# A change to a kernel

A Trainium2 kernel in raw Bass. Each change is traced through the code before it is run; then its result is given, and at the end why.

## The inputs

From the reference program:

~~~python
D_MODEL = 1024
BATCH = 1
SEQ = 512
DEPTH = 2
GRID_W = 64
CTX_LEN = 256
N_MOD = 9
D_FF = 2816
MACARON = 0.5
A_HEADS = 8
QK_NOPE = 64
QK_ROPE = 32
V_DIM = 64
Q_RANK = 384
KV_RANK = 256
A_WIDTH = A_HEADS * V_DIM
ATTN_SCALE = 1.0 / math.sqrt(QK_NOPE + QK_ROPE)
ROPE_BASE = 10000.0
Q_BLOCK = 128
CHUNK = 128
B_GROUPS = 4
B_GROUP_CH = 128
B_WIDTH = B_GROUPS * B_GROUP_CH
OFF_KV = Q_RANK
OFF_KR = Q_RANK + KV_RANK
OFF_B = OFF_KR + QK_ROPE
IN_E = OFF_B + 2 * B_WIDTH
CONV_W = 31
LN_EPS = 1e-5
RMS_EPS = 1e-6
ALPHA = (2 * DEPTH) ** 0.25
BETA = (8 * DEPTH) ** -0.25
N_EVEN = (DEPTH + 1) // 2
N_ODD = DEPTH // 2
_first_inputs = first_inputs
_narrow_inputs = first_inputs
DEPTH_2 = 1
GLA_HEADS = 4
GLA_DK = 128
GLA_DV = 128
GLA_RANK = 16
GLA_TAU = 16.0
GLA_CHUNK = 16
DIL_PATTERNS = ((128, 1), (512, 4), (2048, 16))
DIL_GROUPS = 3
DIL_HEADS = 4
DIL_DH = 128
DIL_BLOCK = 128
N_GROUPS = 4
EXPERTS_PER_GROUP = 8
N_EXPERTS = N_GROUPS * EXPERTS_PER_GROUP
TOP_K = 2
def setup_inputs(seed=0):
    out = dict(first_inputs(seed))
    for name, value in second_inputs(seed + 1).items():
        if name != "x":
            out[name + "_2"] = value
    return out
def setup_inputs(seed=0):
    import zlib
    import numpy as np
    out = dict(_drawn_inputs(seed))
    spreads = {}
    factors = {'gla_out_norm_g_2': 3.579,
     'dil_q_norm_g_2': 8.0,
     'dil_k_norm_g_2': 8.0,
     'b_branch_gate_2': 8.0,
     'b_router_group_2': 6.793,
     'b_router_expert_2': 6.36,
     'norm2_g_2': 2.827}
    for name, (base, spread) in spreads.items():
        noise = np.random.default_rng([zlib.crc32(name.encode()), seed]).standard_normal(out[name].shape)
        drawn = base * np.exp(spread * noise) if base else spread * noise
        out[name] = jnp.asarray(drawn.astype(out[name].dtype))
    for name, factor in factors.items():
        out[name] = (out[name] * factor).astype(out[name].dtype)
    return out
~~~

## The kernel

This version passes the check below. Parts that the changes do not touch are left out, as marked.

~~~python
import math
from contextlib import ExitStack
import concourse.bass as bass
from concourse import mybir
P = 128
ACT = mybir.ActivationFunctionType
ALU = mybir.AluOpType
AXX = mybir.AxisListType.X
F32 = mybir.dt.float32
F32R = mybir.dt.float32r
U32 = mybir.dt.uint32
I32 = mybir.dt.int32
D = 1024
KD = D // P
S = 512
# ... lines 16 to 23 left out
LN_EPS = 1e-5
# ... lines 25 to 33 left out
GH = 4
# ... lines 35 to 37 left out
GROUPS = 3
# ... lines 39 to 44 left out
BLOCK = 32
# ... lines 46 to 178 left out
def plan_weights(k):
    a, w = k.a, k.weights
    def first_mod(view, kk):
        shift, scale = (rows_of(a["w_mod"][0])[:, :, D * x + kk * P:D * x + (kk + 1) * P] for x in range(2))
        return wide(view[:, D:2 * D], P), scale, wide(view[:, 0:D], P), shift, k.shifts[kk % SLOTS]
    def first_gate(view, kk):
        return wide(view, D, 2), rows_of(a["w_mod"][0])[:, kk:kk + 2, 2 * D:3 * D]
# ... lines 186 to 204 left out
    def first_plan():
# ... lines 206 to 212 left out
        def rest(view, i, r):
            what, x = loads[r]
            if what == "unit":
                gate, up = (w13[:, :, at + x * P:at + (x + 1) * P] for at in (0, FF))
                return wide(view[:, D:2 * D], P), up, wide(view[:, 0:D], P), gate, k.shifts[(len(HEAD_LOADS) + r) % SLOTS]
# ... lines 218 to 223 left out
            if x == 2 * LAST_GROUP:
                return wide(view, D, 2), w2[:, 2 * x:2 * x + 2, :]
# ... lines 226 to 244 left out
    def pw(view, i, r):
        at = (1 - r % 2) * D + (r // 2) * 256 + i * 512
# ... lines 247 to 258 left out
    def merge(view, i, r):
        if r < 2 and i or r >= 2 and not i:
            return wide(view), rows_of(a["w_branch_gate_2"][0])[:, :, span(i * 256 + D * (r % 2), 256)]
# ... lines 262 to 278 left out
def idle_products(k, pe, bank, n):
    for _ in range(n):
        pe.matmul(bank[:, 0:P], k.ident[:], k.ones[:], start=True, stop=True)
# ... lines 282 to 290 left out
class ColumnSums:
# ... lines 292 to 294 left out
    def dve(self, dve, acc, q, done):
        conds = self.conds
        for x in range(conds):
            dve.transpose(self.spare[:, x, :], acc[:, x, :]).then_inc(self.s_turn, 1)
# ... lines 299 to 351 left out
def first_stage(k, name, segments, extra):
# ... lines 353 to 364 left out
    with ExitStack() as st:
        sb = lambda n, shape, dt: st.enter_context(nc.sbuf_tensor(f"{name}_{n}", shape, dt))
        with ExitStack() as late:
            spare = [late.enter_context(nc.sbuf_tensor(f"{name}_tiles{x}", [P, KD, T], F32)) for x in range(2)]
# ... lines 369 to 375 left out
        with ExitStack() as early:
            rows = early.enter_context(nc.sbuf_tensor(f"{name}_token_rows", [P, NT, D], F32))
# ... lines 378 to 388 left out
        acc, turned = room[:, 0:512], room[:, 512:1024]
# ... lines 390 to 417 left out
        half = lambda r: k.PS[r // 2][:, 512 * (r % 2):512 * (r % 2) + 512]
# ... lines 419 to 431 left out
        def raw_of(n):
# ... lines 433 to 440 left out
            if g == LAST_GROUP:
                return wide(W.slot(place("w2", 2 * g)), D, 2)[:, :, m * P:(m + 1) * P]
# ... lines 443 to 491 left out
        def _(pool):
            pool.memset(k.ones[:], 1.0).then_inc(s_clear, 1)
# ... lines 494 to 940 left out
        def _(dve):
# ... lines 942 to 999 left out
            def modulation(j, first_row, last_row):
                for kk in range(first_row, last_row):
# ... lines 1002 to 1007 left out
                    if kk == 0:
                        ins = dve.tensor_scalar(acc, row, k.cond[:, 0, kk:kk + 1], None, ALU.mult)
                    else:
                        dve.wait_ge(s_acc, KD * j + kk)
                        ins = dve.scalar_tensor_tensor(acc, row, k.cond[:, 0, kk:kk + 1], acc, ALU.mult, ALU.add)
                    ins.then_inc(s_acc, 1)
                if last_row == KD:
# ... lines 1015 to 1017 left out
                    dve.transpose(turned, acc).then_inc(s_mturn, 1)
# ... lines 1019 to 1165 left out
STEPS = dict(added=KD, summed=KD - 1, mean=1, centred=KD, squared=KD, acc=KD - 1, var=1, rs=1, root=2, scaled=KD, hi=KD, lo=KD, tiles=KD)
# ... lines 1167 to 1172 left out
class Boundary:
    def __init__(self, k, st, name, ledger, columns, bufs, operand, keeps=True, **changed):
# ... lines 1175 to 1177 left out
        self.R, self.ssq, self.sq, self.z = bufs
# ... lines 1179 to 1183 left out
        self.idle = dict(mean=0, var=0, lo=(0, 0))
# ... lines 1185 to 1187 left out
    def wait(self, eng, what, n, u):
        eng.wait_ge(self.ledger.sem[what][u], self.base[what] + n)
    def inc(self, ins, what, u):
        ins.then_inc(self.ledger.sem[what][u], 1)
# ... lines 1192 to 1195 left out
    def bank(self, u, m):
        r = 4 * u + m % 3
        return self.k.PS[r // 2][:, 512 * (r % 2):512 * (r % 2) + HALF]
    def sums(self, u):
        x = self.k.PS[2 * u + 1]
        return x[:, 512:512 + HALF], x[:, 512 + HALF:1024]
    def x(self, u, kk):
        return self.source[:, kk, HALF * u:HALF * u + HALF]
    def half(self, u):
        return slice(HALF * u, HALF * u + HALF)
    def pe_mean(self, pe, u):
# ... lines 1207 to 1210 left out
        self.inc(pe.matmul(self.sums(u)[0], self.k.ones[:], self.k.x_sum[:, self.half(u)], start=True, stop=True), "mean", u)
    def pe_var(self, pe, u):
        if u == 0:
            idle_products(self.k, pe, self.bank(u, 0), self.idle["var"])
        self.wait(pe, "acc", KD - 1, u)
        self.inc(pe.matmul(self.sums(u)[1], self.k.ones[:], self.ssq, start=True, stop=True), "var", u)
    def act_square(self, act, u, kk):
        self.wait(act, "centred", kk + 1, u)
        if u and kk == 0:
            self.wait(act, "acc", KD - 1, 0)
        self.inc(act.activation(self.sq[:, kk, :], self.x(u, kk), ACT.Square), "squared", u)
    def act_root(self, act, u, nth=0):
        R = self.R[:, self.half(u)]
        self.wait(act, "rs", nth + 1, u)
        self.inc(act.activation(R, R, ACT.Ln), "root", u)
        self.wait(act, "root", 2 * nth + 1, u)
        self.inc(act.activation(R, R, ACT.Exp, scale=-0.5), "root", u)
    def act_hi(self, act, u, kk):
# ... lines 1229 to 1231 left out
        self.inc(act.activation(self.h_hi[:, kk, self.half(u)], self.z[:, kk % 4, :], ACT.Identity, bias=self.B[:, kk:kk + 1]), "hi", u)
    def dve_last_sum(self, dve, u, order):
# ... lines 1234 to 1236 left out
        self.inc(dve.tensor_tensor(total, total, self.x(u, order[KD - 1]), ALU.add), "summed", u)
    def dve_centre(self, dve, u, kk):
        if kk == 0:
            self.wait(dve, "mean", 1, u)
            self.wait_added(dve, KD, u)
        self.inc(dve.scalar_tensor_tensor(self.x(u, kk), self.sums(u)[0], -1.0 / D, self.x(u, kk), ALU.mult, ALU.add), "centred", u)
    def dve_square_sum(self, dve, u, kk):
        self.wait(dve, "squared", kk + 1, u)
        if kk > 1:
            self.wait(dve, "acc", kk - 1, u)
        self.inc(dve.tensor_tensor(self.ssq, self.sq[:, 0, :] if kk == 1 else self.ssq, self.sq[:, kk, :], ALU.add), "acc", u)
    def dve_rs(self, dve, u):
        self.wait(dve, "var", 1, u)
        self.inc(dve.tensor_scalar(self.R[:, self.half(u)], self.sums(u)[1], 1.0 / D, LN_EPS, ALU.mult, ALU.add), "rs", u)
# ... lines 1251 to 1255 left out
    def dve_scale(self, dve, u, kk):
# ... lines 1257 to 1260 left out
        self.inc(dve.scalar_tensor_tensor(self.z[:, kk % 4, :], self.x(u, kk), self.A[:, kk:kk + 1], self.R[:, self.half(u)],
                                          ALU.mult, ALU.mult), "scaled", u)
    def dve_lo(self, dve, u, kk):
        self.wait(dve, "hi", kk + 1, u)
        at = self.half(u)
        self.inc(dve.scalar_tensor_tensor(self.h_lo[:, kk, at], self.z[:, kk % 4, :], self.B[:, kk:kk + 1], self.h_hi[:, kk, at].bitcast(F32),
                                          ALU.add, ALU.subtract), "lo", u)
    def pool_sum(self, pool, u, order, j):
# ... lines 1269 to 1272 left out
        self.inc(pool.tensor_tensor(total, self.x(u, order[0]) if j == 1 else total, self.x(u, order[j]), ALU.add), "summed", u)
    def dve_rescale(self, dve, kk):
        if kk == 0:
            self.wait(dve, "scaled", KD, 1)
        dve.scalar_tensor_tensor(self.k.X[:, kk, 0:S], self.k.X[:, kk, 0:S], self.AG[:, kk:kk + 1], self.R[:],
# ... lines 1278 to 1281 left out
    def pool_rescale(self, pool, kk):
        if kk == 0:
            self.wait(pool, "scaled", KD, 1)
        pool.tensor_tensor(self.k.X[:, kk, 0:S], self.k.X[:, kk, 0:S], self.R[:], ALU.mult).then_inc(self.ledger.rescaled, 1)
    def act_keep(self, act, kk):
        act.wait_ge(self.ledger.rescaled, self.kept_before + kk + 1)
        act.activation(self.k.X[:, kk, 0:S], self.k.X[:, kk, 0:S], ACT.Identity, scale=self.AG[:, kk:kk + 1],
                       bias=self.AB[:, kk:kk + 1]).then_inc(self.ledger.kept, 1)
    def wait_kept(self, eng):
        eng.wait_ge(self.ledger.kept, self.kept_before + KD)
class Modulated(Boundary):
    def __init__(self, k, st, name, ledger, l, idx, ln, bufs, operand, bias=None):
        super().__init__(k, st, name, ledger, [k.col[:, COLUMN[n] + ln:COLUMN[n] + ln + KD] for n in ("ln_g", "ln_b")], bufs, operand)
        self.mod, self.idx, self.bias = k.mod[l], idx, bias
    def columns(self, dve):
        link = lambda ins: chained(dve, self.ledger.chain, self.ledger.n, ins)
        j = 24 * self.idx
        shift, scale = self.mod[:, 0, j:j + 8], self.mod[:, 0, j + 8:j + 16]
        dve.tensor_tensor(self.A[:], self.gain, scale, ALU.mult)
        link(dve.tensor_tensor(self.B[:], self.shift, scale, ALU.mult))
        dve.tensor_tensor(self.B[:], self.B[:], shift, ALU.add)
        dve.tensor_scalar(self.AG[:], self.gain, ALPHA, None, ALU.mult)
        link(dve.tensor_scalar(self.AB[:], self.shift, ALPHA, None, ALU.mult))
        if self.bias is not None:
# ... lines 1306 to 1311 stand in the diff
        self.source = self.finished = None
    def wait_added(self, eng, n, u):
        eng.wait_ge(self.finished, n)
    def variance(self, u):
        return self.k.PS[3][:, 0:HALF] if u == 0 else self.sums(u)[1]
    def pe_var(self, pe, u):
        if u:
            return super().pe_var(pe, u)
        for kk in range(KD):
            self.wait(pe, "squared", kk + 1, u)
            ins = pe.matmul(self.variance(u), self.k.ones[:], self.sq[:, kk, :], start=kk == 0, stop=kk == KD - 1)
            self.inc(ins, "var" if kk == KD - 1 else "acc", u)
    def act_square(self, act, u, kk):
        self.wait(act, "centred", kk + 1, u)
        if u and kk == 0:
            self.wait(act, "var", 1, 0)
        self.inc(act.activation(self.sq[:, kk, :], self.x(u, kk), ACT.Square), "squared", u)
    def dve_rs(self, dve, u):
        self.wait(dve, "var", 1, u)
        self.inc(dve.tensor_scalar(self.R[:, self.half(u)], self.variance(u), 1.0 / D, LN_EPS, ALU.mult, ALU.add), "rs", u)
    def columns(self, dve):
        dve.sem_inc(self.ledger.cols, 1)
    def dve_scale(self, dve, u, kk):
# ... lines 1335 to 1337 left out
        self.inc(dve.tensor_tensor(self.z[:, kk % 4, :], self.x(u, kk), self.R[:, self.half(u)], ALU.mult), "scaled", u)
    def act_hi(self, act, u, kk):
# ... lines 1340 to 1342 left out
        self.inc(act.activation(z, z, ACT.Silu, **of), "hi", u)
    def dve_lo(self, dve, u, kk):
        self.wait(dve, "hi", kk + 1, u)
        at = self.half(u)
        self.inc(dve.tensor_tensor(self.h_lo[:, kk, at], self.z[:, kk % 4, :], self.h_hi[:, kk, at].bitcast(F32), ALU.subtract), "lo", u)
class Twice(Boundary):
    def __init__(self, k, st, name, ledger, columns, second_gain, bufs, operand):
        super().__init__(k, st, name, ledger, columns, bufs, operand, squared=2 * KD, var=2, rs=2, root=4, scaled=2 * KD)
# ... lines 1351 to 1353 left out
    def dve_normal(self, dve, u, kk):
        if kk == 0:
            self.wait(dve, "root", 2, u)
        self.inc(dve.scalar_tensor_tensor(self.x(u, kk), self.x(u, kk), self.gain[:, kk:kk + 1], self.R[:, self.half(u)],
                                          ALU.mult, ALU.mult), "scaled", u)
    def act_square(self, act, u, kk):
        if u and kk == 0:
            self.wait(act, "var", 2, 0)
        self.wait(act, "centred", kk + 1, u)
        self.inc(act.activation(self.sq[:, kk, :], self.x(u, kk), ACT.Square), "squared", u)
    def act_square_again(self, act, u, kk):
        if kk == 0:
            self.wait(act, "acc", KD - 1, u)
        self.wait(act, "scaled", kk + 1, u)
        self.inc(act.activation(self.sq[:, kk, :], self.x(u, kk), ACT.Square, bias=self.shift[:, kk:kk + 1]), "squared", u)
    def pe_var_again(self, pe, u):
        for kk in range(KD):
            self.wait(pe, "squared", KD + kk + 1, u)
            ins = pe.matmul(self.sums(u)[0], self.k.ones[:], self.sq[:, kk, :], start=kk == 0, stop=kk == KD - 1)
        self.inc(ins, "var", u)
    def dve_rs_again(self, dve, u):
        self.wait(dve, "var", 2, u)
        self.inc(dve.tensor_scalar(self.R[:, self.half(u)], self.sums(u)[0], 1.0 / D, RMS_EPS, ALU.mult, ALU.add), "rs", u)
    def dve_scale(self, dve, u, kk):
# ... lines 1378 to 1380 left out
        self.inc(dve.scalar_tensor_tensor(self.z[:, kk % 4, :], self.x(u, kk), self.shift[:, kk:kk + 1], self.R[:, self.half(u)],
                                          ALU.add, ALU.mult), "scaled", u)
    def act_hi(self, act, u, kk):
        self.wait(act, "scaled", KD + kk + 1, u)
        self.inc(act.activation(self.h_hi[:, kk, self.half(u)], self.z[:, kk % 4, :], ACT.Copy, scale=self.second_gain(kk)), "hi", u)
    def dve_lo(self, dve, u, kk):
        self.wait(dve, "hi", kk + 1, u)
        at = self.half(u)
        self.inc(dve.scalar_tensor_tensor(self.h_lo[:, kk, at], self.z[:, kk % 4, :], self.second_gain(kk), self.h_hi[:, kk, at].bitcast(F32),
# ... lines 1390 to 1392 left out
        for kk in range(KD):
            dve.tensor_scalar(self.k.X[:, kk, 0:S], self.k.X[:, kk, 0:S], self.shift[:, kk:kk + 1], None, ALU.add).then_inc(self.ledger.kept, 1)
        self.wait_kept(dve)
HALF = S // 2
TAIL = (3, 0, 1, 2)
ORDER = ((0, 1, 2, 3), (1, 2, 3, 0))
class Opening:
    def region(self, w, c):
        return w[:, SLOT * (c % 2):SLOT * (c % 2) + SLOT]
    def pe_head(self, pe, nb, during):
        k = self.k
        for u in range(2):
            for c in range(2):
# ... lines 1406 to 1411 left out
                for kk in range(KD):
                    nb.wait(pe, "lo", kk + 1, u)
                    for b in range(2):
                        bank = k.PS[2 * c + b][:, 512 * u:512 * u + HALF]
                        ins = split_product(pe, bank, hi[:, kk, b * P:(b + 1) * P], lo[:, kk, b * P:(b + 1) * P],
                                            self.h_hi[:, kk, at], self.h_lo[:, kk, at], [(0, HALF)], kk == 0, kk == KD - 1)
# ... lines 1418 to 1420 left out
class Ffn(Opening):
    def __init__(self, k, st, name, l, s, idx, extra, bufs, base, partial=None):
        self.k, self.idx, self.extra, self.base, self.mod = k, idx, extra, base, k.mod[l]
        self.h_hi, self.h_lo, self.f_hi, self.f_lo, self.w_hi, self.w_lo, self.tmp, self.acc = bufs
# ... lines 1425 to 1435 left out
        if extra:
            self.sums = ColumnSums(k, sem, partial, 1, self.acc[:, 1:2, :])
# ... lines 1438 to 1459 left out
    def pe_columns(self, pe):
        first, chunks = 2 * self.extra.first, (FGS + 1) * self.A
        self.sums.pe(pe, self.cols[:, first:first + 2 * chunks, 0:1].rearrange("p m w -> p w m"), chunks, self.s_col)
# ... lines 1463 to 1469 left out
        bank = (Y if c >= n else U if c % 2 else G)
# ... lines 1471 to 1505 left out
    def pe_tail(self, pe, nb, during):
        pe.wait_ge(self.s_silu, FGS * FG + FREST)
        for u in range(2):
            for j, t in enumerate(ORDER[u]):
                pe.wait_ge(self.s_lo, FGS * CH + (FREST + t + 1))
                hi, lo = (wide(self.tail_region(w, t), 256, FREST) for w in (self.w_hi, self.w_lo))
                for b in range(2):
# ... lines 1513 to 1516 left out
                    for kk in range(FREST):
                        if u == 0 and x == 0:
                            pe.wait_ge(self.s_flo, FGS * FG + (kk + 1))
                        ins = split_product(pe, nb.bank(u, x), hi[:, kk, b * P:(b + 1) * P], lo[:, kk, b * P:(b + 1) * P],
                                            self.f_hi[:, kk, nb.half(u)], self.f_lo[:, kk, nb.half(u)], [(0, HALF)], kk == 0, kk == FREST - 1)
                        if kk == FREST - 1:
                            nb.inc(ins, "tiles", u)
# ... lines 1524 to 1594 left out
    def dve_modulation(self, dve, i, n, c):
        before = sum(extras_of(n, self.extra)[:c])
        for q in range(before, before + extras_of(n, self.extra)[c]):
# ... lines 1598 to 1600 left out
            out = self.acc[:, 0, :]
# ... lines 1602 to 1609 left out
            self.sums.dve(dve, self.acc[:, 0:1, :], i * self.A + q, i * self.A + q)
# ... lines 1611 to 1635 left out
def by_bank(bank):
    return bank[:].rearrange("p (u t) -> p u t", u=2)[:, :, 0:HALF]
def split_halves(x):
    return x.rearrange("p (u t) -> p u t", u=2)
class Projection:
# ... lines 1641 to 1655 left out
    def bank(self, nb, u, x):
        return self.k.PS[0][:, 512 * x + HALF * u:512 * x + HALF * u + HALF] if x < 2 else nb.bank(u, x)
# ... lines 1658 to 1677 left out
    def pe_first(self, pe, nb):
        hi, lo = (wide(self.region(w, 0)) for w in (self.w_hi, self.w_lo))
        for kk in range(KD):
            pe.wait_ge(self.s_lo, kk * self.PIECES // KD + 1)
            pe.wait_ge(self.s_xlo, kk + 1)
            for x in range(2):
# ... lines 1684 to 1690 left out
                for u in range(2):
                    nb.inc(pe.matmul(self.bank(nb, u, x), w_lo, self.x_hi[:, kk, nb.half(u)], start=False, stop=u == 1), "tiles", u)
    def pe_rest(self, pe, nb, during):
        for u in range(2):
            for x in range(2, KD):
# ... lines 1696 to 1702 left out
                for kk in range(KD):
                    ins = split_product(pe, nb.bank(u, x), hi[:, kk, b * P:(b + 1) * P], lo[:, kk, b * P:(b + 1) * P],
                                        self.x_hi[:, kk, nb.half(u)], self.x_lo[:, kk, nb.half(u)], [(0, HALF)], kk == 0, kk == KD - 1)
                    if kk == KD - 1:
                        nb.inc(ins, "tiles", u)
                    during(u, x, kk)
class Convolution(Opening):
    def __init__(self, k, st, name, bufs, base, Y, out, tmp, shifted, taps, columns):
# ... lines 1711 to 1716 left out
        self.s_spread, self.s_diag, self.s_tap, self.s_acc, self.s_out = (
            sem("tap_columns"), sem("diagonals"), sem("taps"), sem("sums"), sem("convolved"))
# ... lines 1719 to 1784 left out
    def pool_taps(self, pool, m):
# ... lines 1786 to 1791 left out
        ones = self.k.fold[:].unsqueeze(1).unsqueeze(1).broadcast_to([P, STACK, n, BLOCK])
        taps = self.columns[:, m, :, 0:n].unsqueeze(3).broadcast_to([P, STACK, n, BLOCK])
        pool.tensor_tensor(out, ones, taps, ALU.mult).then_inc(self.s_diag, 1)
# ... lines 1795 to 1836 left out
        for kk in range(0, 4):
# ... lines 1838 to 1841 left out
        for kk in range(4, 8):
# ... lines 1843 to 1891 left out
class Halves:
# ... lines 1893 to 1914 left out
    def pe_half(self, pe, before, nb, u, during):
        for j, c in enumerate(self.ORDER[u]):
            pe.wait_ge(self.s_lo[c], 1)
            hi, lo = (wide(self.region(part, c)) for part in range(2))
            def step(b, kk):
                x = 2 * j + b
                ins = split_product(pe, nb.bank(u, x), hi[:, kk, b * P:(b + 1) * P], lo[:, kk, b * P:(b + 1) * P],
                                    self.h_hi[:, kk, nb.half(u)], self.h_lo[:, kk, nb.half(u)], [(0, HALF)], kk == 0, kk == KD - 1)
                if kk == KD - 1:
                    nb.inc(ins, "tiles", u)
# ... lines 1925 to 1961 left out
def centre_and_square(dve, nb, u, during=lambda kk: None):
    for kk in range(KD):
        nb.dve_centre(dve, u, kk)
        if kk >= 2:
            nb.dve_square_sum(dve, u, kk - 1)
        during(kk)
    nb.dve_square_sum(dve, u, KD - 1)
def scale_and_split(dve, nb, u, during=lambda kk: None):
    nb.dve_scale(dve, u, 0)
    for kk in range(KD):
        if kk + 1 < KD:
            nb.dve_scale(dve, u, kk + 1)
        nb.dve_lo(dve, u, kk)
        during(kk)
class Crossing:
    def __init__(self, nb, gate, order, bank, following, first=0, done=None, free=(4, 6), sums=(3, 4, 1), adds=None):
        self.nb, self.gate, self.order, self.bank, self.following, self.first = nb, gate, order, bank, following, first
        self.done, self.free = first if done is None else done, free
        self.mean_at, self.var_tile, self.var_at = sums
        self.adds = adds or dict(mean=[0], centre={4: [1]}, var=[2, 3], sweep={0: [4], 1: [5], 2: [6], 4: [7]})
    def pe_in_tail(self, pe, u, x, kk):
        if (u, x, kk) == (1, self.first, self.mean_at):
            self.nb.pe_mean(pe, 0)
        if (u, x, kk) == (1, self.var_tile, self.var_at):
            self.nb.pe_var(pe, 0)
    def pe_head(self, pe):
# ... lines 1988 to 1994 stand in the diff
        for u in range(2):
            for j in range(1, KD - 1):
                self.nb.pool_sum(pool, u, self.order[u], j)
    def pool_keeps(self, pool):
        for kk in range(KD):
            self.nb.pool_keep(pool, kk)
    def pool(self, pool):
        self.pool_sums(pool)
        self.pool_keeps(pool)
    def act(self, act):
        nb, following = self.nb, self.following
        act.preload_act_table_set(LOG_EXP)
        for kk in range(KD):
            nb.act_square(act, 0, kk)
        nb.wait(act, "tiles", self.free[0], 1)
        following.act_hi(act, 0, 0, FG)
        nb.act_root(act, 0)
        for kk in range(KD):
            nb.act_hi(act, 0, kk)
# ... lines 2014 to 2016 left out
        for kk in range(KD):
            nb.act_square(act, 1, kk)
        nb.act_root(act, 1)
        for kk in range(KD):
            nb.act_hi(act, 1, kk)
    def dve_add(self, dve, u, x):
        nb, m = self.nb, self.order[u][x]
        for v in range(2) if x < self.first else (u,):
            nb.wait(dve, "tiles", x + 1, v)
        nb.inc(dve.scalar_tensor_tensor(nb.x(u, m), self.bank(u, x), self.gate(m), nb.x(u, m), ALU.mult, ALU.add), "added", u)
    def second(self, dve, xs):
        for x in xs:
            self.dve_add(dve, 1, x)
            if x == KD - 1:
                self.nb.dve_last_sum(dve, 1, self.order[1])
    def dve_first_half(self, dve, prepare):
        for x in range(self.done, 4):
            self.dve_add(dve, 0, x)
        prepare()
        for x in range(max(4, self.done), KD):
            self.dve_add(dve, 0, x)
        self.nb.dve_last_sum(dve, 0, self.order[0])
        self.second(dve, self.adds["mean"])
        centre_and_square(dve, self.nb, 0, lambda kk: self.second(dve, self.adds["centre"].get(kk, ())))
        self.second(dve, self.adds["var"])
        self.nb.dve_rs(dve, 0)
        self.following.dve_lo(dve, 0, 0, FG)
    def dve(self, dve, prepare=lambda: None):
        self.dve_first_half(dve, prepare)
# ... lines 2046 to 2052 stand in the diff
        if c in (2, 3, 4, 5):
            self.nb.dve_rescale(dve, 2 * (c - 2))
            self.nb.dve_rescale(dve, 2 * (c - 2) + 1)
        if c == FG:
            self.nb.wait_kept(dve)
class CrossingTwice(Crossing):
    def pe_head(self, pe):
        nb = self.nb
        nb.pe_var_again(pe, 0)
        nb.pe_mean(pe, 1)
        def during(u, c, kk):
            if (u, c, kk) == (0, 1, 1):
                nb.pe_var(pe, 1)
            if (u, c, kk) == (0, 1, KD - 1):
                nb.pe_var_again(pe, 1)
        self.following.pe_head(pe, nb, during)
    def act(self, act):
        nb, following = self.nb, self.following
        act.preload_act_table_set(LOG_EXP)
        for kk in range(KD):
# ... lines 2073 to 2076 left out
        for kk in range(KD):
# ... lines 2078 to 2081 left out
        for kk in range(KD):
# ... lines 2083 to 2085 left out
        for kk in range(KD):
            nb.act_square_again(act, 1, kk)
        nb.act_root(act, 1, 1)
        for kk in range(KD):
            nb.act_hi(act, 1, kk)
    def dve(self, dve, prepare=lambda: None):
        nb, following = self.nb, self.following
        self.dve_first_half(dve, prepare)
        for kk in range(KD):
# ... lines 2095 to 2098 left out
        for kk in range(4):
            nb.dve_centre(dve, 1, kk)
        following.dve_lo(dve, 0, 1, FG)
        def squares(kk):
            if kk + 4 < KD:
                nb.dve_centre(dve, 1, kk + 4)
# ... lines 2105 to 2107 left out
        nb.dve_rs(dve, 1)
        for kk in range(KD):
# ... lines 2110 to 2112 left out
class Activation(Crossing):
    def __init__(self, nb, following, after):
        self.nb, self.following, self.after, self.order = nb, following, after, [list(range(KD))] * 2
    def pe_means(self, pe):
        self.nb.pe_mean(pe, 0)
        self.nb.pe_mean(pe, 1)
        self.nb.pe_var(pe, 0)
    def pe_first_half(self, pe):
        def during(u, x, kk):
            if (u, x, kk) == (0, 4, 5):
                self.nb.pe_var(pe, 1)
# ... lines 2124 to 2131 left out
        nb = self.nb
        act.preload_act_table_set(LOG_EXP)
        for kk in range(KD):
# ... lines 2135 to 2137 left out
        for kk in range(KD):
# ... lines 2139 to 2141 left out
        for kk in range(KD):
# ... lines 2143 to 2146 left out
        for kk in range(KD):
            nb.act_hi(act, 1, kk)
    def dve(self, dve):
        nb, after = self.nb, self.after
        nb.dve_last_sum(dve, 0, self.order[0])
        nb.dve_last_sum(dve, 1, self.order[1])
        for kk in range(KD):
            nb.dve_centre(dve, 0, kk)
        nb.dve_rs(dve, 0)
# ... lines 2156 to 2160 left out
        centre_and_square(dve, nb, 1, early({3: (0, 1), 7: (2,)}))
        nb.dve_rs(dve, 1)
# ... lines 2163 to 2165 left out
STACK = P // BLOCK
# ... lines 2167 to 2170 left out
def trunk(k, room, operand, gates):
    nc, W = k.nc, k.weights
    with ExitStack() as st:
# ... lines 2174 to 2177 left out
        tmp, acc = sb("swiglu", [P, 2, S]), sb("modulation_acc", [P, 4, 256])
        partials = [acc[:, 2 + i:3 + i, 0:2 * (FGS + 1) * e.count * (P // BLOCK)].rearrange("p x (m b) -> p x m b", b=P // BLOCK)
                    for i, e in enumerate((MOD_IN_F01, MOD_IN_F10))]
        norm_bufs = sb("rstd", [P, S]), k.x_sum[:, S:S + HALF], k.X[:, :, S:S + HALF], sb("scaled", [P, 4, HALF])
# ... lines 2182 to 2192 left out
        for n in (n01, n02, n10):
            n.idle["var"] = 6
        n10.idle["lo"] = (4, 0)
        cn.idle["lo"] = (20, 0)
        n11.idle.update(mean=5, lo=(4, 0))
# ... lines 2198 to 2207 left out
        acc_row = acc[:].rearrange("p a b -> p (a b)")
# ... lines 2209 to 2211 left out
        bufs = (h_hi, h_lo, f_hi, f_lo, w_hi, w_lo, tmp, acc)
# ... lines 2213 to 2216 left out
        conv = base(Convolution(k, st, "c_in", in_bufs, at[-1], room[:].rearrange("p (k t) -> p k t", k=KD), conv_out, tmp,
                                shifted, k.X[:, :, S:S + HALF], columns))
# ... lines 2219 to 2225 left out
        to_one = Crossing(n01, gate(0, 1), by_m, lambda u, x: out.bank(n01, u, x), one, first=2, sums=(4, 4, 6),
                          adds=dict(mean=[], centre={4: [2]}, var=[3], sweep={0: [4], 1: [5], 2: [6], 4: [7]}))
        to_two = Crossing(n02, gate(0, 2), by_tail, n02.bank, two)
        to_conv = Crossing(n10, gate(1, 0), by_tail, n10.bank, conv)
        to_three = Crossing(n11, gate(1, 1), back.order, n11.bank, three, done=6, free=(2, 4), sums=(3, 3, 1),
                            adds=dict(mean=[], centre={5: [0, 1]}, var=[2], sweep={0: [3], 2: [4], 5: [5], 7: [6]}, late=[7]))
        to_back = Activation(cn, back, to_three)
        to_last = CrossingTwice(n12, gate(1, 2), by_tail, n12.bank, last,
                                adds=dict(mean=[0], centre={4: [1]}, var=[2, 3], sweep={1: [4], 3: [5], 6: [6]}, late=[7]))
# ... lines 2235 to 2357 left out
    before = k.X[:, 0, 0:T] if m == 1 else k.x_sum[:, 0:T]
# ... lines 2359 to 2362 left out
class InputNorm:
    def __init__(self, k, st, segments, z, squares, idx):
        sb = lambda n, shape: st.enter_context(k.nc.sbuf_tensor(f"n00_{n}", shape, F32))
        self.k, self.segments, self.z, self.idx = k, segments, z, idx
        self.sq, self.ssq, self.R = *squares, sb("rstd", [P, T0])
# ... lines 2368 to 2370 left out
        (self.s_mean, self.s_cen, self.s_sq, self.s_var, self.s_rs, self.s_root, self.s_cols, self.s_z, self.s_rescaled, self.s_chain,
         self.s_acc) = (
            sem("mean"), sem("centred"), sem("squared"), sem("var"), sem("rs"), sem("root"), sem("columns"), sem("scaled"), sem("rescaled"),
            sem("chain"), sem("square_sums"))
        self.mu, self.var = k.PS[0][:, 0:T0], k.PS[1][:, 0:T0]
# ... lines 2376 to 2378 left out
    def pe(self, pe):
        halves = ((0, S), (S, C))
        idle_products(self.k, pe, unread(self.k), 5)
        for at, n in halves:
            ins = pe.matmul(self.mu[:, at:at + n], self.k.ones[:], self.k.x_sum[:, at:at + n], start=True, stop=True)
        ins.then_inc(self.s_mean, 1)
        idle_products(self.k, pe, unread(self.k), 13)
        for kk in range(KD):
            pe.wait_ge(self.s_sq, kk + 1)
            ins = pe.matmul(self.var[:, 0:S], self.k.ones[:], self.sq[:, kk % 2, 0:S], start=kk == 0, stop=kk == KD - 1)
            if kk >= self.BY_DVE:
                ins = pe.matmul(self.var[:, S:T0], self.k.ones[:], self.sq[:, kk % 2, S:T0], start=kk == self.BY_DVE, stop=kk == KD - 1)
            ins.then_inc(self.s_var, 1)
            if kk == self.BY_DVE:
                pe.wait_ge(self.s_acc, self.BY_DVE - 1)
                pe.matmul(self.var[:, S:T0], self.k.ones[:], self.ssq, start=False, stop=False)
    def act(self, act):
        act.preload_act_table_set(LOG_EXP)
        for kk in range(KD):
# ... lines 2398 to 2401 left out
            act.activation(self.sq[:, kk % 2, :], self.k.X[:, kk, :], ACT.Square).then_inc(self.s_sq, 1)
        act.wait_ge(self.s_rs, 1)
        act.activation(self.R[:], self.R[:], ACT.Ln).then_inc(self.s_root, 1)
        act.wait_ge(self.s_root, 1)
        act.activation(self.R[:], self.R[:], ACT.Exp, scale=-0.5).then_inc(self.s_root, 1)
    def act_hi(self, act, x_hi, done):
        act.wait_ge(self.s_cols, 1)
        for i, (which, at, n, kk) in enumerate(self.steps()):
# ... lines 2410 to 2424 left out
    def dve_centre(self, dve):
        dve.wait_ge(self.s_mean, 1)
        for kk in range(KD):
            dve.scalar_tensor_tensor(self.k.X[:, kk, :], self.mu, -1.0 / D, self.k.X[:, kk, :], ALU.mult, ALU.add).then_inc(self.s_cen, 1)
            if 2 <= kk <= self.BY_DVE:
                self.dve_square_sum(dve, kk - 1)
        dve.wait_ge(self.s_var, KD)
        dve.tensor_scalar(self.R[:], self.var, 1.0 / D, LN_EPS, ALU.mult, ALU.add).then_inc(self.s_rs, 1)
    def dve_square_sum(self, dve, kk):
# ... lines 2434 to 2436 left out
        of = lambda m: self.sq[:, m % 2, S:T0]
        dve.tensor_tensor(self.ssq, of(0) if kk == 1 else self.ssq, of(kk), ALU.add).then_inc(self.s_acc, 1)
    def dve_scale(self, dve, i):
        which, at, n, kk = self.steps()[i]
        dve.scalar_tensor_tensor(self.z[:, kk % 2, at:at + n], self.k.X[:, kk, at:at + n], self.A[:, which, kk:kk + 1],
                                 self.R[:, at:at + n], ALU.mult, ALU.mult).then_inc(self.s_z, 1)
# ... lines 2443 to 2445 left out
        for i, (which, at, n, kk) in enumerate(self.steps()):
# ... lines 2447 to 2453 left out
    def pool_keep(self, pool, s):
        pool.wait_ge(self.s_cols, 1)
        pool.wait_ge(s.x_lo, len(self.steps()))
        for kk in range(KD):
            x = self.k.X[:, kk, 0:S]
            pool.tensor_tensor(x, x, self.R[:, 0:S], ALU.mult).then_inc(self.s_rescaled, 1)
# ... lines 2460 to 2572 left out
def product_stage(k, name, jobs, used=(), pool=None, dve_first=None, dve_last=None, loads=(), pe_needs_loads=True, parts=None, later_loads=(), tail=None, tiles_first=0, ahead=0, behind=0):
# ... lines 2574 to 2580 left out
    with ExitStack() as st:
# ... lines 2582 to 2693 left out
        def _(dve):
# ... lines 2695 to 2699 left out
            elif parts:
# ... lines 2701 to 2703 left out
                if norm:
                    norm.dve_centre(dve)
# ... lines 2706 to 2742 left out
        for kk in range(kt):
# ... lines 2744 to 2758 left out
        for kk in range(KD):
# ... lines 2760 to 2763 left out
def even_mixer(k, room):
    nc, a = k.nc, k.a
    BOTH = [(0, 0, S), (1, S, C)]
    with ExitStack() as st:
# ... lines 2768 to 2782 left out
        with ExitStack() as inner:
# ... lines 2784 to 2786 left out
            stats, mv, rs = sb("sgu_st", [P, ST, 6]), sb("sgu_mv", [P, ST, 2]), sb("sgu_rs", [P, ST])
# ... lines 2788 to 2795 left out
            def norm_job(x, squares, rstd, kt, n, width, gain, after):
                def pe_part(pe, bank, s):
                    pe.wait_ge(s.act, s.acts_before(after))
                    for kk in range(kt):
                        for at, w in parts.halves(n):
                            ins = pe.matmul(bank[:, at:at + w], k.ones[:], squares[:, kk, at:at + w], start=kk == 0, stop=kk == kt - 1)
# ... lines 2802 to 2822 left out
            def statistics(dve, bank, s):
# ... lines 2824 to 2829 left out
                return dve.tensor_scalar(rs[:], mv[:, :, 1], LN_EPS, None, ALU.add)
            def centred(dve, bank, s):
                s.link(dve, dve.reciprocal(rs[:], rs[:]))
                for t in range(ST):
                    ins = dve.tensor_scalar(VT[:, t, :], VT[:, t, :], mv[:, t, 0:1], rs[:, t:t + 1], ALU.subtract, ALU.mult)
# ... lines 2835 to 2846 left out
            def gelu(m):
                def act_part(act, bank, s):
                    if m == 0:
                        act.wait_ge(s.out, 5)
                    if m == 1:
                        act.wait_ge(s.dve, s.dves_before(gate_at))
                        act.activation(rs[:], rs[:], ACT.Sqrt)
# ... lines 2854 to 2964 left out
def latent_attention(k, QT, KT, V, AB, P_hi, P_lo):
# ... lines 2966 to 2968 left out
    with ExitStack() as st:
        sb = lambda n, shape: st.enter_context(nc.sbuf_tensor(n, shape, F32))
        probs, low_buf = sb("att_probs", [P, 8, T0]), sb("att_low_part", [P, 2, S])
        mx, neg, rs, ri = sb("mx", [P, 8]), sb("neg", [P, 8]), sb("rs", [P, 8]), sb("ri", [P, 8])
# ... lines 2973 to 3031 left out
        def _(dve):
# ... lines 3033 to 3039 left out
            def norm(n):
# ... lines 3041 to 3043 left out
                dve.reciprocal(ri[:, n % 8:n % 8 + 1], rs[:, n % 8:n % 8 + 1]).then_inc(s_ri, 1)
# ... lines 3045 to 3071 left out
        def _(act):
            def expo(n):
# ... lines 3074 to 3077 left out
                act.activation(Pr(n), k.PS[n % 2][:, 0:T0], ACT.Exp, bias=neg[:, n % 8:n % 8 + 1], scale=ATTN_SCALE,
                               accum_out=rs[:, n % 8:n % 8 + 1]).then_inc(s_exp, 1)
# ... lines 3080 to 3107 left out
def second_block(k, room, out, stop):
    nc = k.nc
    k.h_dram = [nc.dram_tensor(f"normed_input{i}", (P, KD, S), F32R).ap() for i in range(2)]
    with ExitStack() as st:
        R, OG = (room[:, at:at + GH * S].rearrange("p (h t) -> p h t", h=GH) for at in (0, GH * S))
        with ExitStack() as early:
            alibi_room = early.enter_context(nc.sbuf_tensor("alibi_room", [P, 2 * KD * S], F32))
        with ExitStack() as inner:
            operand = [inner.enter_context(nc.sbuf_tensor(f"operand_{n}", [P, KD, S], F32R)) for n in ("hi", "lo")]
            trunk(k, room, operand, R)
# ... lines 3118 to 3121 left out
            linear_attention(k, operand, R, OG, tail)
# ... lines 3123 to 3129 left out
            dil = dict(q=by_head(R, GH) + [k.x_sum[:, 0:S]] + by_head(more_q, GROUPS * GH - 5),
# ... lines 3131 to 3146 left out
        self.before = {g: sb(f"decay_before_in_{g}", [P, N]) for g in self.LEVELS}
# ... lines 3148 to 3174 left out
def linear_attention(k, operand, R, OG, tail):
# ... lines 3176 to 3266 left out
class ScanTail:
    def __init__(self, k, OG):
        self.k, self.first, self.OG = k, None, OG
        self.s_sum, self.s_ln, self.s_exp, self.s_gated, self.s_done = (k.sem(f"gs_{n}") for n in ("sums", "logs", "roots", "gated", "scaled"))
    def rs(self, t):
        return self.first[:, t] if t < 2 else self.k.X[:, GH * (t - 2):GH * (t - 1), S:S + P]
    def sums(self, t):
        return self.k.PS[1 if t == ST - 1 else 3][:, 0:GH * P]
    def act_log(self, act, t):
        act.wait_ge(self.s_sum, ST if t >= 2 else t + 1)
        act.activation(self.rs(t), self.sums(t).rearrange("p (h t) -> p h t", t=P), ACT.Ln, scale=1.0 / P, bias=self.k.rms_eps[:]).then_inc(self.s_ln, 1)
    def act_root(self, act, t):
        act.wait_ge(self.s_ln, t + 1)
        act.activation(self.rs(t), self.rs(t), ACT.Exp, scale=-0.5).then_inc(self.s_exp, 1)
    def dve_scaled(self, dve, t):
# ... lines 3282 to 3284 left out
        dve.tensor_tensor(out, out, self.rs(t), ALU.mult).then_inc(self.s_done, 1)
# ... lines 3286 to 3297 left out
def gla_scan(k, parts, V, of_tile, masks, R, OG, tail):
# ... lines 3299 to 3301 left out
    with ExitStack() as st:
        sb = lambda n, shape: st.enter_context(nc.sbuf_tensor(f"gs_{n}", shape, F32))
        KET, AT, SS = sb("k_to_end_turned", [P, ST - 1, S]), sb("att", [P, 3, 2, P]), sb("states", [P, GH, 2, P])
        sq = sb("squares", [P, 2, GH, P])
# ... lines 3306 to 3309 left out
        s_sq, s_sum, s_ln, s_gated = sem("squared"), tail.s_sum, tail.s_ln, tail.s_gated
# ... lines 3311 to 3320 left out
        def _(pe):
# ... lines 3322 to 3356 left out
            def sums(t):
                pe.wait_ge(s_sq, t + 1)
                if 0 < t < ST - 1:
                    pe.wait_ge(s_ln, t)
                pe.matmul(tail.sums(t), k.ones[:], sq[:, t % 2, :, :].rearrange("p h t -> p (h t)"), start=True, stop=True).then_inc(s_sum, 1)
# ... lines 3362 to 3375 left out
        def _(act):
# ... lines 3377 to 3379 left out
            def square(t):
# ... lines 3381 to 3383 left out
                act.activation(sq[:, t % 2, :, :], heads(OG, t), ACT.Square).then_inc(s_sq, 1)
# ... lines 3385 to 3399 left out
        def _(dve):
            def gated(t):
                dve.wait_ge(s_sq, t + 1)
                dve.scalar_tensor_tensor(heads(OG, t), heads(OG, t), gain, heads(R, t), ALU.mult, ALU.mult).then_inc(s_gated, 1)
# ... lines 3404 to 3425 left out
def dilated_projection(k, operand, dil, tail):
    nc, a = k.nc, k.a
    w = a["w_in_2"][0]
    with ExitStack() as st:
# ... lines 3430 to 3432 left out
        sq = lambda i: spare[:, i % 2, :, :]
# ... lines 3434 to 3506 left out
def dilated_scores(k, dil, shared, OA):
# ... lines 3508 to 3513 left out
    with ExitStack() as st:
# ... lines 3515 to 3517 left out
        neg, rs, ri, rqs = sb("dneg", [P, 3]), sb("drs", [P, 3]), sb("dri", [P, 3]), sb("drq", [P, GROUPS * GH * ST])
# ... lines 3519 to 3580 left out
        def _(dve):
# ... lines 3582 to 3604 left out
            def inverse(n):
                dve.wait_ge(s_exp, n + 1)
                dve.reciprocal(ri[:, n % 3:n % 3 + 1], rs[:, n % 3:n % 3 + 1]).then_inc(s_ri, 1)
# ... lines 3608 to 3611 left out
        def _(act):
            def expo(n):
# ... lines 3614 to 3617 left out
                act.activation(SC[:, n % 3, 0:w], SC[:, n % 3, 0:w], ACT.Exp, bias=neg[:, n % 3:n % 3 + 1],
                               accum_out=rs[:, n % 3:n % 3 + 1]).then_inc(s_exp, 1)
# ... lines 3620 to 3737 left out
def project_and_route(k, MX, XR, HR, operands, slot_rows, chances, pairs, ids, tokens):
# ... lines 3739 to 3741 left out
    with ExitStack() as st:
# ... lines 3743 to 3746 left out
        before, eid, gid = sb("rt_before", [P, P]), sb("rt_expert_ids", [P, EXPERTS]), sb("rt_gid", [P, EXPERTS])
# ... lines 3748 to 3754 left out
        hot, both, sel = sb("rt_hot", [P, 2, ST, EXPERTS]), sb("rt_both", [P, ST, EXPERTS]), sb("rt_sel", [P, 2, ST, EXPERTS])
# ... lines 3756 to 3764 left out
        s_whi, s_wlo, s_xhi, s_xlo, s_out, s_add, s_xg, s_sq, s_sum, s_ss, s_var, s_root, s_rt = (
            sem("w_hi"), sem("w_lo"), sem("x_hi"), sem("x_lo"), sem("projected"), sem("added"), sem("gained"), sem("squared"),
            sem("square_sum"), sem("sums"), sem("variance"), sem("log"), sem("root"))
# ... lines 3768 to 3773 left out
        bank = lambda m: k.PS[m % 4][:, 0:512]
# ... lines 3775 to 3906 left out
        def _(dve):
# ... lines 3908 to 3933 left out
            dve.tensor_scalar(rstd[:], rstd[:], 1.0 / D, RMS_EPS, ALU.mult, ALU.add).then_inc(s_var, 1)
# ... lines 3935 to 4021 left out
def experts(k, XR, HR, last_rows, slot_rows, chances, pairs, ids, tokens, gates, out):
    nc = k.nc
    raw, landed = k.raw, k.raw_landed
    with ExitStack() as st:
# ... lines 4026 to 4043 left out
        ratio, sums = chances
# ... lines 4045 to 4057 left out
        s_yhi, s_ylo, s_1, s_2, s_own, s_sum, s_store = (
            sem("y_hi"), sem("y_lo"), sem("first_choice"), sem("second_choice"), sem("last_rows"), sem("sums"), sem("stored"))
# ... lines 4060 to 4452 left out
def build(nc, a, out, stop=None):
# ... lines 4454 to 4466 left out
    with ExitStack() as st:
        sb = lambda n, shape, dt=F32: st.enter_context(nc.sbuf_tensor(n, shape, dt))
        k.ident, k.ones = sb("ident", [P, P]), sb("ones", [P, P])
# ... lines 4470 to 4479 left out
        k.PS = [st.enter_context(nc.psum_tensor(f"banks{i}", [P, 1024], F32)) for i in range(4)]
# ... lines 4481 to 4489 left out
        room = st.enter_context(nc.sbuf_tensor("room", [P, KD * (S + 2 * PAD)], F32))
# ... lines 4491 to 4545 left out
~~~

## The check

Each version is built for the chip and then run in the instruction-level simulator with its race detector on. The run must end, and the outputs must be finite and agree with the reference within bounds. A version can fail by a data race, a semaphore race, a deadlock, NaN or inf, wrong values, a read of memory that it has not written, or a refusal by the build. The simulator fills memory that was never written with NaN and refuses most reads of bytes that still belong to an earlier tile.

## Change 1, to the kernel above

~~~diff
--- before.py
+++ after.py
@@ -1306,6 +1306,13 @@
             link(dve.tensor_tensor(self.k.cond2[:], self.bias, self.mod[:, 0, j + 16:j + 24], ALU.mult))
             link(dve.tensor_tensor(self.AB[:], self.AB[:], self.k.cond2[:], ALU.add))
         dve.sem_inc(self.ledger.cols, 1)
+    def pe_var(self, pe, u):
+        if u == 0:
+            return super().pe_var(pe, u)
+        for kk in range(KD):
+            self.wait(pe, "squared", kk + 1, u)
+            ins = pe.matmul(self.sums(u)[1], self.k.ones[:], self.sq[:, kk, :], start=kk == 0, stop=kk == KD - 1)
+            self.inc(ins, "var" if kk == KD - 1 else "acc", u)
 class Activated(Boundary):
     def __init__(self, k, st, name, ledger, columns, bufs, operand):
         super().__init__(k, st, name, ledger, columns, bufs, operand, keeps=False, added=0, tiles=0)
@@ -1988,7 +1995,7 @@
         def during(u, c, kk):
             if (u, c, kk) == (0, 0, 3):
                 self.nb.pe_mean(pe, 1)
-            if (u, c, kk) == (0, 1, 3):
+            if (u, c, kk) == (0, 1, KD - 1):
                 self.nb.pe_var(pe, 1)
         self.following.pe_head(pe, self.nb, during)
     def pool_sums(self, pool):
@@ -2046,7 +2053,8 @@
         scale_and_split(dve, self.nb, 0, lambda kk: self.second(dve, self.adds["sweep"].get(kk, ())))
         self.following.dve_lo(dve, 0, 1, FG)
         self.second(dve, self.adds.get("late", ()))
-        centre_and_square(dve, self.nb, 1)
+        for kk in range(KD):
+            self.nb.dve_centre(dve, 1, kk)
         self.nb.dve_rs(dve, 1)
         scale_and_split(dve, self.nb, 1)
     def dve_keep(self, dve, c):
~~~

### Trace

1. The diff, in order.
   - Hunk 1 adds `Modulated.pe_var`. For u = 0 it calls the base method. For u = 1 it issues eight matmuls of `k.ones` by `sq[:, kk, :]` into `sums(1)[1]`, with increments on `acc` and `var`.
   - Hunk 2 moves the `pe_var(pe, 1)` call in `Crossing.pe_head` from (0, 1, 3) to (0, 1, 7).
   - Hunk 3 replaces `centre_and_square(dve, nb, 1)` in `Crossing.dve` by eight `dve_centre` calls. The seven adds into `ssq` go for u = 1, along with their waits on `squared` and `acc`.

2. Counts. `STEPS` has `acc=KD-1` = 7 and `var=1`. The new loop increments `acc` for kk = 0..6, which is 7, and `var` at kk = 7, which is 1. The base offsets of later boundaries therefore still hold. `acc` of u = 1 is now raised by PE instead of DVE. `dve_rs(1)` waits for `var`, the eighth matmul, and matmuls complete in program order, so the seven `acc` increments precede any later boundary's. The counts agree.

3. Which classes are affected? `to_one`, `to_two`, `to_conv` and `to_three` are plain `Crossing`. `n12` goes through `CrossingTwice`, which has its own `pe_head` and `dve`. `Activated` overrides `pe_var` and is driven by `Activation`, whose DVE part still calls `centre_and_square` for u = 1. The constructors of n01, n02, n10 and n11 are left out; the bias and `columns` code suits `Modulated`.

4. Can PE at (0, 1, 7) block something it waits for? It waits for `squared` 1..8 of u = 1. ACT squares after `centred` 1..8, and DVE centres after `mean` of u = 1, issued by PE at (0, 0, 3). DVE first finishes `scale_and_split` of u = 0 and `following.dve_lo(dve, 0, 1, FG)`, both feeding PE work ahead of (0, 1, 7). `CrossingTwice` uses the same (0, 1, KD - 1) point, so the callback is reached. No cycle appears.

5. Is `sq` safe? `act_square` for u = 1, kk = 0 waits for `acc` 7 of u = 0, still counted by DVE in `dve_first_half`. The u = 1 squares are read by PE after `squared` kk+1. A later overwrite comes behind `var` and `rs`. Each `sq` operand is fp32 in SBUF, 256 columns wide, and is written before it is read. This closes.

6. Where does the result go? `sums(1)` uses x = `PS[3]`. The mean is at columns 512..767 and the variance at 768..1023. The Trainium skill's PSUM page gives 512 fp32 per 2 KiB bank, so both lie in one bank, the eighth, on all four quadrants.

7. Who reads that bank meanwhile? `dve_centre(dve, 1, kk)` reads `self.sums(u)[0]`, columns 512..767, for every kk. By hand:
   - DVE centres kk = 0 and `centred` becomes 1.
   - ACT squares kk = 0 and `squared` becomes 1.
   - PE passes `self.wait(pe, "squared", 1, 1)` and writes columns 768..1023 with start true.
   - DVE may be at kk = 1..7, reading columns 512..767 of the same bank.

   In the middle, matmul kk = 3 needs only four centrings, so reads 4..7 are free of it. Only matmul kk = 7 is behind all eight.

8. Did the base version order this? It waited for `acc` 7. The last `dve_square_sum` needs `squared` 8, thus `centred` 8, so every mean read came before the one variance matmul. The new loop has dropped that edge.

9. Does the later call position restore it? At (0, 1, 7) PE has consumed `lo` of u = 0 and weight chunk 1. DVE produces both before it begins to centre u = 1. Nothing ahead of that point waits for `centred` of u = 1. Eight DVE operations may well end in time while PE runs chunk 1, but that is duration, not a semaphore.

10. Does the start flag damage the mean? It clears bits and not data, so the values of columns 512..767 stay. The fault is access, not arithmetic. The Trainium skill's PSUM page says a TensorE write and a VectorE read in one bank and quadrant at once raise `PSUM_COLLISION`, even on disjoint columns.

11. Does other code respect this granularity? `Activated.variance(0)` moves to `PS[3][:, 0:HALF]`, away from the mean of u = 0 in `PS[1]`, exactly where PE sums squares during centring. `dve_add` waits for both halves when `x < self.first`, where both share a bank. For u = 1 the new method has no such separation.

12. Weighing: counts, progress and `sq` hold. The unordered pair is the variance matmuls kk = 0..6 against the centring reads of `PS[3]` columns 512..767. A bank conflict is the forecast; the remaining doubt is whether the detector judges by order or by simulated time.

Verdict before the run: it fails with a data race (chance of passing: 24 in 100).

### Result

The version failed with a data race.

~~~text
PsumBankConflict: PSUM bank conflict (core 0): PE WRITE(banks3) and the earlier DVE READ(banks3) both use PSUM bank 7, partitions 0-31, and nothing orders them: the earlier instruction is DVE instruction #900 and engine PE is only synchronized with DVE instructions through #893.
Prior Instruction I-19207 : DVE TensorScalarPtr out=[dt.float32@X_set+5632:[[6144, 128], [1, 256]]] in=[dt.float32@banks3_set+512:[[1024, 128], [1, 256]], -0.0009765625, dt.float32@X_set+5632:[[6144, 128], [1, 256]]] op0=AluOpType.mult reverse0=False op1=AluOpType.add reverse1=False apply_transpose=False is_tensor_scalar_addr=False is_scalar_tensor_tensor=True is_tensor_tensor_scan=False negate_second_output=False  update:S[norm_centred1]++1
Current Instruction I-10260 :  PE Matmult wait:S[norm_squared1]>=1 out=[dt.float32@banks3_set+768:[[1024, 128], [1, 256]]] in=[dt.float32@X_set+512:[[6144, 128], [1, 256]], dt.float32@ones_set:[[128, 128], [1, 128]]] start_tensor_calc=True stop_tensor_calc=False tile_size=(128, 128) tile_position=(0, 0)  update:S[norm_acc1]++1
~~~

## Trying a fix

Steps 7 and 8 found it: `Matmult` I-10260 writes `banks3` at 768 after only `norm_squared1` >= 1, while DVE #900, I-19207, reads `banks3` at 512. Both use bank 7, and PE knows DVE only through #893. PE must wait for all eight centrings before the first matmul.

~~~diff
--- before.py
+++ after.py
@@ -1310,4 +1310,5 @@
         if u == 0:
             return super().pe_var(pe, u)
+        self.wait(pe, "centred", KD, u)
         for kk in range(KD):
             self.wait(pe, "squared", kk + 1, u)
~~~

Each centring increments `centred` at its completion, so count `KD` puts every read of the mean before the first variance write. No increment is added. The base waited for `acc` 7, which already implied this count at an earlier PE point, so a deadlock is unlikely. The remaining risk is another user of `sq` or of `acc` in left-out lines, which the first conflict may have hidden. Chance of passing: 88 in 100.

The patched version passed the check.

The run confirms that the patch cures the fault: the mean reads precede the first variance write, and PE still sums the squares. It gives up the overlap of those matmuls with the centrings. "PE must wait for all eight centrings" holds only while both sums share a bank; a variance in a bank other than 7 that is free at that point would remove this conflict too. The slice of `Activated.variance(0)`, `PS[3][:, 0:HALF]`, is not free there: `Opening.pe_head` accumulates its product for u = 0, c = 1, b = 1 in `k.PS[2 * c + b][:, 512 * u:512 * u + HALF]`, which is the same slice. The patched version was not run on a chip.

## Why change 1 failed

The rule is that two engines' accesses to one PSUM bank and quadrant need an order, whatever their columns. Before the change, PE's wait for the complete `acc` sum supplied it.

On a chip an actual overlap would harm: the Trainium skill's PSUM page says a TensorE write and a VectorE read in one bank and quadrant raise `PSUM_COLLISION`, disjoint columns included, and reads mostly return wrong data. Whether they overlap there was not run.

The trace in hindsight. Steps 6 to 8 decided it, and they hold. Step 9 rightly refused to let the later call position stand for an order.

Steps 3 and 4 lean partly on left-out lines: the constructors of the boundaries and part of `pe_head`. The doubt in step 12, order or simulated time, is settled by "nothing orders them". The trace named no second fault, and the patched version showed none in the check.

To carry over. When one matmul behind a complete sum becomes a loop that starts after the first partial result, check which accesses of other engines the old wait ordered, reads and writes alike, and compare them with the new writes by PSUM bank and quadrant, not by column.
